# A change to a kernel

A Trainium2 kernel in raw Bass for eight cores. Each change is traced through the code before it is run; then its result is given, and at the end why.

## The inputs

From the reference program:

~~~python
D_MODEL = 1024
BATCH = 2
SEQ = 8192
DEPTH = 2
D_MIX = D_MODEL
HEAD_DIM = 64
N_HEADS = 8
N_KV_HEADS = 2
Q_PER_KV = N_HEADS // N_KV_HEADS
D_ATTN = N_HEADS * HEAD_DIM
D_KV = N_KV_HEADS * HEAD_DIM
WINDOW = 128
BLOCK = 128
N_GM_GROUPS = 8
GM_GROUP_DIM = 64
D_GM = N_GM_GROUPS * GM_GROUP_DIM
CHUNK = 128
D_IN = D_ATTN + 2 * D_KV + D_ATTN + 3 * D_GM
EPS = 1e-6
NEG_INF = -1e30
def setup_inputs(seed: int = 0) -> dict:
    key = jax.random.key(seed)
    ks = jax.random.split(key, 12)
    f32 = jnp.float32
    x = jax.random.normal(ks[0], (BATCH, SEQ, D_MODEL), f32)
    c = jax.random.normal(ks[1], (BATCH, D_MODEL), f32)
    w_ada = jax.random.normal(ks[2], (DEPTH, D_MODEL, 3 * D_MODEL), f32) * D_MODEL ** -0.5
    b_ada = jax.random.normal(ks[3], (DEPTH, 3 * D_MODEL), f32) * 0.02
    norm_gain = 1.0 + 0.01 * jax.random.normal(ks[4], (DEPTH, D_MODEL), f32)
    w_in = jax.random.normal(ks[5], (DEPTH, D_MODEL, D_IN), f32) * D_MODEL ** -0.5
    q_gain = 1.0 + 0.01 * jax.random.normal(ks[6], (DEPTH, HEAD_DIM), f32)
    k_gain = 1.0 + 0.01 * jax.random.normal(ks[7], (DEPTH, HEAD_DIM), f32)
    sink = jax.random.normal(ks[8], (DEPTH, N_HEADS), f32) * 0.5
    w_s = jax.random.normal(ks[9], (DEPTH, N_GM_GROUPS, CHUNK, CHUNK), f32) * (0.5 * CHUNK ** -0.5)
    b_s = 1.0 + 0.01 * jax.random.normal(ks[10], (DEPTH, N_GM_GROUPS, CHUNK), f32)
    w_out = jax.random.normal(ks[11], (DEPTH, D_MIX, D_MODEL), f32) * D_MIX ** -0.5
    return {"x": x, "c": c, "w_ada": w_ada, "b_ada": b_ada, "norm_gain": norm_gain,
            "w_in": w_in, "q_gain": q_gain, "k_gain": k_gain, "sink": sink,
            "w_s": w_s, "b_s": b_s, "w_out": w_out}
~~~

## The kernel

This version passes the check below. Parts that the changes do not touch are left out, as marked.

~~~python
import contextlib
import numpy as np
import ml_dtypes
import concourse.bass as bass
import concourse.mybir as mybir
from concourse.bass_utils import run_bass_kernel_spmd
F32 = mybir.dt.float32
BF16 = mybir.dt.bfloat16
AF = mybir.ActivationFunctionType
ALU = mybir.AluOpType
AX = mybir.AxisListType
D = 1024
SEQ = 8192
NCORES = 8
DEPTH = 2
D_IN = 2816
OWN = 16
NB = OWN + 4
NPAIR = 17
NCOL = 88
EPS = 1e-6
FAR = 262144.0
SECS = {"ga": (0, 512), "gg": (512, 512), "u": (1024, 512), "kv": (1536, 256), "vg": (1792, 512), "q": (2304, 512)}
class Queue:
    def __init__(self, h):
        self.h = h
        self.passed = {}
    def wait_ge(self, sem, value):
        if self.passed.get(sem, 0) < value:
            self.h.wait_ge(sem, value)
            self.passed[sem] = value
class Unit:
    def __init__(self, u, blocks, before):
        self.u, self.blocks, self.before = u, blocks, before
        self.n = len(blocks)
        self.w = self.n * 128
        self.upto = before + self.n
        self.mixed = blocks[0][0] != blocks[-1][0]
        self.layer = blocks[0][0]
        self.pair = None
        self.xslot = None
class Pair:
    def __init__(self, g, unit):
        self.g, self.unit = g, unit
        self.l = unit.layer
        self.b = [blk[1] for blk in unit.blocks]
def plan():
# ... lines 48 to 52 left out
    for n in units:
        if n.n == 2 and not n.mixed:
            n.pair = Pair(len(pairs), n)
            pairs.append(n.pair)
    slot = 0
    for n in units:
        if n.u not in (0, 10):
            n.xslot = slot % 4
            slot += 1
    return units, pairs
def _bc_last(ap, n):
    return bass.AP(tensor=ap.tensor, offset=ap.offset, ap=[list(x) for x in ap.ap] + [[0, n]])
def build_program():
    nc = bass.Bass("TRN2", target_bir_lowering=False)
    es = contextlib.ExitStack()
    def dram(name, shape, dt, kind):
        return nc.dram_tensor(name, list(shape), dt, kind=kind).ap()
    IN = "ExternalInput"
# ... lines 71 to 84 left out
    def sb(name, shape, dt):
        return es.enter_context(nc.sbuf_tensor("sb_" + name, list(shape), dt))
    def sem(name):
        return es.enter_context(nc.semaphore(name))
# ... lines 89 to 92 left out
    WA = sb("WA", [128, 8 * 2816], BF16)
    WB = sb("WB", [128, 8 * 768], BF16)
# ... lines 95 to 123 left out
    PT = [sb(f"PT{i}", [128, 512], BF16) for i in range(6)]
# ... lines 125 to 135 left out
    ps = [es.enter_context(nc.psum_tensor(f"ps{i}", [128, 512], F32)) for i in range(8)]
# ... lines 137 to 172 left out
    s_xsq, s_ml, s_ms, s_xr, s_tr, s_ht = (sem("s_" + n) for n in ("xsq", "ml", "ms", "xr", "tr", "ht"))
# ... lines 174 to 183 left out
    d_tr = sem("d_tr")
# ... lines 185 to 191 left out
    def norm_at(g):
        return {6: [9, 10], 7: [11], 8: [12, 13]}.get(g, [g + 3] if g < 6 else [g + 5] if g < 16 else [])
    def turn_at(g):
        us = {8: [11, 12]}.get(g, [g + 3] if g < 8 else [g + 4] if g < 16 else [])
        return [units[u] for u in us]
    def kv_at(g):
        us = {0: [], 8: [10, 11]}.get(g, [g + 2] if g < 8 else [g + 3])
        return [units[u] for u in us if u < len(units)]
    def at_step(g):
        p = [pairs[i] if 0 <= i < NPAIR else None for i in (g - 1, g, g + 1)]
        return p[0], p[1], p[2] if g else None
    def pe_turns(n):
        return sum(2 for m in units[:n.u + 1] if m.u not in by_dma)
    def turned(n):
        if n.u in by_dma:
            return d_tr, sum(16 * m.n for m in units[:n.u + 1] if m.u in by_dma)
        return s_tr, pe_turns(n)
    def kslot(n, i):
        return (n.u % 4) * 2 + i
    def kplace(n, i):
        return slice((n.u % 3) * 256 + i * 128, (n.u % 3) * 256 + (i + 1) * 128)
    def keys(p, i, r):
        return place[p.l, p.b[i] + r - 1]
    def done_with(n):
        return sum(p.unit.u <= n.u - 3 for p in pairs)
    def scored(n):
        return max([12 * p.g + (i * 2 + kv) * 3 + r + 1 for p in pairs for i in range(2) for kv in range(2)
                    for r in range(3) if keys(p, i, r)[0].u == n.u - 3], default=0)
    def nth_x(n):
        return sum(m.xslot == n.xslot and m.u not in early for m in units[:n.u + 1])
    def x_buf(n, i):
        if n.xslot is None:
            nth = {(0, 0): 1, (10, 0): 2, (10, 1): 3}[n.u, i]
            return xh, d_xh, 16 * nth
        if n.u in early:
            return xres[n.xslot][i], d_xe[n.u - 2][i], 16
        return xres[n.xslot][i], d_x[n.xslot][i], 16 * nth_x(n)
    def stored(n, i):
        return d_st[n.xslot][i], 16 * sum(m.xslot == n.xslot and m.pair is not None for m in units[:n.u + 1])
    def after(n):
        return next((m for m in units[n.u + 1:] if m.xslot == n.xslot), None)
    bA, bB, bC, bD = 0, 7, 1, 2
    def ada1_part(g, k):
        return (g - 2) * 2 + k if 2 <= g <= 4 else None
    def tensor_program():
        pe = Queue(nc.tensor)
        drained = [None] * 8
        def bank(i):
            if drained[i]:
                pe.wait_ge(*drained[i])
            return ps[i]
        def ada0():
# ... lines 244 to 247 left out
            for kc in range(8):
                pe.wait_ge(d_ada0[kc], 16)
                for dc in range(16):
                    m = nc.tensor.matmul(pada[:, dc:dc + 1], lhsT=ada0_st[kc][:, dc * 128:(dc + 1) * 128],
                                         rhs=cond_bf[:, kc:kc + 1], start=False, stop=(kc == 7 and dc == 15),
                                         skip_group_check=True)
            m.then_inc(s_ada0, 1)
            drained[0] = (s_adad, 1)
        def gate0(hf, bk):
            pe.wait_ge(s_condbc, 1)
            pg = bank(bk)
            for kc in range(8):
                pe.wait_ge(d_gate0[kc // 6], 16)
                m = nc.tensor.matmul(pg[:], lhsT=condbc[:, kc, :], rhs=gate0_st[kc][:, hf * 512:(hf + 1) * 512],
                                     start=(kc == 0), stop=(kc == 7))
            m.then_inc(s_g0, 1)
            drained[bk] = (s_adad, 2 + hf)
# ... lines 265 to 285 left out
        def turn(n, hf, bk):
            tb = bank(bk).bitcast(BF16)
            for c in range(4):
                for i in range(n.n):
                    pe.wait_ge(s_xr, n.before + i + 1)
                    m = nc.tensor.transpose(tb[:, c * 256 + i * 128:c * 256 + (i + 1) * 128],
                                            xr[i][:, (4 * hf + c) * 128:(4 * hf + c + 1) * 128], identb)
            m.then_inc(s_tr, 1)
            drained[bk] = (s_ht, 2 * n.u + hf + 1)
        def k_proj(n, bk):
            H = hT[n.u % 3]
            pk = bank(bk)
            parts = [(i, i + 1) for i in range(2)] if n.mixed else [(0, n.n)]
            for i0, i1 in parts:
                W = woff[n.blocks[i0][0], "kv"]
# ... lines 301 to 307 left out
        def k_norm(n, bk):
            pe.wait_ge(s_ksq, n.u + 1)
            nc.tensor.matmul(ps[bk][:, 256:256 + n.w], lhsT=BD, rhs=ksq[:, 0:n.w], start=True, stop=True
                             ).then_inc(s_kss, 1)
        def v_proj(n, bk):
            H = hT[n.u % 3]
            pv = bank(bk)
            for i in range(n.n):
                W = woff[n.blocks[i][0], "kv"]
                for kc in range(8):
                    m = nc.tensor.matmul(pv[:, i * 128:(i + 1) * 128], lhsT=H[:, kc, i * 128:(i + 1) * 128],
                                         rhs=W[:, kc, 128:256], start=(kc == 0), stop=(kc == 7))
            m.then_inc(s_vv, 1)
            drained[bk] = (s_va, n.u + 1)
        def project(p, sec, jp, bk, signal, freed):
            H = hT[p.unit.u % 3]
            W = woff[p.l, sec]
# ... lines 325 to 334 left out
        def vgm(p, i, bk):
            H = hT[p.unit.u % 3]
            W = woff[p.l, "vg"]
            pe.wait_ge(d_w["vg"], 16 * (p.l + 1))
            o = bank(bk)
            for kc in range(8):
                m = nc.tensor.matmul(o[:], lhsT=H[:, kc, i * 128:(i + 1) * 128], rhs=W[:, kc, :],
                                     start=(kc == 0), stop=(kc == 7))
            m.then_inc(s_vg, 1)
            drained[bk] = (s_vn, 2 * p.g + i + 1)
        def gmlp(p, i, bk):
            o = bank(bk)
            pe.wait_ge(d_wst[p.l], 16)
            pe.wait_ge(s_rb, DEPTH)
            nc.tensor.matmul(o[:], lhsT=Lb, rhs=Rb[:, p.l], start=True, stop=False, skip_group_check=True)
            pe.wait_ge(s_vn, 2 * p.g + i + 1)
            for gr in range(8):
                h = slice(64 * (gr % 2), 64 * (gr % 2) + 64)
                m = nc.tensor.matmul(o[h, (gr // 2) * 128:(gr // 2 + 1) * 128], lhsT=vn[i][:, gr * 64:(gr + 1) * 64],
                                     rhs=WsT[:, p.l, gr, :], start=False, stop=(gr == 7), skip_group_check=True)
            m.then_inc(s_gm, 1)
            drained[bk] = (s_ygm, 2 * p.g + i + 1)
        def q_norm(p, jp, bk):
            qss = bank(bk)
            pe.wait_ge(s_qsq, 2 * p.g + jp + 1)
            nc.tensor.matmul(qss[:], lhsT=BD, rhs=qsq[jp][:], start=True, stop=True).then_inc(s_qss, 1)
            drained[bk] = (s_tql, 2 * p.g + jp + 1)
# ... lines 362 to 392 left out
        def out(p, i, hf, bk):
            if p is None:
                return
            o = bank(bk)
            for c in range(8):
                pe.wait_ge(d_wo[hf], 16 * (p.l + 1))
                if c < 4:
                    pe.wait_ge(s_ya, 2 * p.g + i + 1)
                    y = yTa[i][:, c, :]
                else:
                    pe.wait_ge(s_ygm, 2 * p.g + i + 1)
                    y = yTm[:, c - 4, i * 128:(i + 1) * 128]
                m = nc.tensor.matmul(o[:], lhsT=y, rhs=Wout[:, hf, c, :],
                                     start=(c == 0), stop=(c == 7))
            m.then_inc(s_out, 1)
            drained[bk] = (s_oa, 4 * p.g + 2 * i + hf + 1)
        def step(g):
            prev, a, b = at_step(g)
            turns, kvs = turn_at(g), kv_at(g)
            score(a, 0, 0, 0)
            score(a, 0, 0, 1)
            project(a, "ga", 0, bA, s_ga, s_sg)
            project(a, "ga", 1, bB, s_ga, s_sg)
            project(a, "gg", 0, bC, s_gg, s_sgg)
            score(a, 0, 0, 2)
            project(a, "gg", 1, bD, s_gg, s_sgg)
            project(a, "u", 0, bA, s_u, s_ug)
            score(a, 0, 1, 0)
            out(prev, 1, 0, bB)
            k_proj(kvs[0], bC)
            ada1(g, 0, bA)
            weigh(a, 0, 0)
            vgm(a, 0, bD)
            score(a, 0, 1, 1)
            k_norm(kvs[0], bC)
            score(a, 0, 1, 2)
            out(prev, 1, 1, bA)
            if b:
                project(b, "q", 0, bB, s_q, s_qn)
            score(a, 1, 0, 0)
            weigh(a, 0, 1)
            v_proj(kvs[0], bC)
            project(a, "u", 1, bD, s_u, s_ug)
            gmlp(a, 0, bA)
            if b:
                q_norm(b, 0, bC)
            score(a, 1, 0, 1)
            score(a, 1, 0, 2)
            vgm(a, 1, bD)
            if b:
                project(b, "q", 1, bA, s_q, s_qn)
            ada1(g, 1, bC)
            score(a, 1, 1, 0)
            if turns and turns[-1].u not in by_dma:
                turn(turns[-1], 0, bC)
            score(a, 1, 1, 1)
            out(a, 0, 0, bB)
            score(a, 1, 1, 2)
            if b:
                q_norm(b, 1, bC)
            weigh(a, 1, 0)
            out(a, 0, 1, bD)
            if turns and turns[-1].u not in by_dma:
                turn(turns[-1], 1, bC)
            weigh(a, 1, 1)
            gmlp(a, 1, bB)
# ... lines 459 to 540 left out
            score(a, 0, 0, 2)
            vgm(a, 0, bC)
            score(a, 0, 1, 0)
            out(prev, 1, 0, bA)
            score(a, 0, 1, 1)
            weigh(a, 0, 0)
            k_proj(kvs[0], bB)
            score(a, 0, 1, 2)
            project(a, "u", 0, bD, s_u, s_ug)
            k_norm(kvs[0], bB)
            weigh(a, 0, 1)
            score(a, 1, 0, 0)
            score(a, 1, 0, 1)
            v_proj(kvs[0], bA)
            project(a, "u", 1, bD, s_u, s_ug)
            score(a, 1, 0, 2)
            gmlp(a, 0, bB)
            vgm(a, 1, bA)
            score(a, 1, 1, 0)
            out(prev, 1, 1, bC)
            score(a, 1, 1, 1)
            score(a, 1, 1, 2)
            weigh(a, 1, 0)
            weigh(a, 1, 1)
            out(a, 0, 0, bD)
            out(a, 0, 1, bB)
            gmlp(a, 1, bC)
            out(a, 1, 0, bA)
            out(a, 1, 1, bD)
        def eighth(g):
            prev, a, b = at_step(g)
            turns, kvs = turn_at(g), kv_at(g)
            score(a, 0, 0, 0)
            score(a, 0, 0, 1)
            project(a, "gg", 0, bA, s_gg, s_sgg)
            score(a, 0, 0, 2)
            project(a, "ga", 0, bB, s_ga, s_sg)
            project(a, "u", 0, bC, s_u, s_ug)
            project(a, "ga", 1, bD, s_ga, s_sg)
            project(a, "gg", 1, bA, s_gg, s_sgg)
            out(prev, 1, 0, bB)
            turn(turns[0], 0, bC)
            k_proj(kvs[0], bA)
            score(a, 0, 1, 0)
            weigh(a, 0, 0)
            score(a, 0, 1, 1)
            k_norm(kvs[0], bA)
            turn(turns[0], 1, bD)
            score(a, 0, 1, 2)
            out(prev, 1, 1, bB)
            score(a, 1, 0, 0)
            vgm(a, 0, bC)
            k_proj(kvs[1], bD)
            project(b, "q", 0, bA, s_q, s_qn)
            project(a, "u", 1, bB, s_u, s_ug)
            k_norm(kvs[1], bD)
            v_proj(kvs[0], bC)
            q_norm(b, 0, bB)
            weigh(a, 0, 1)
            score(a, 1, 0, 1)
            v_proj(kvs[1], bD)
            gmlp(a, 0, bB)
            vgm(a, 1, bC)
            score(a, 1, 0, 2)
            project(b, "q", 1, bA, s_q, s_qn)
            score(a, 1, 1, 0)
            turn(turns[-1], 0, bD)
            score(a, 1, 1, 1)
            weigh(a, 1, 0)
            out(a, 0, 0, bB)
            score(a, 1, 1, 2)
            q_norm(b, 1, bD)
            out(a, 0, 1, bC)
            turn(turns[-1], 1, bD)
            gmlp(a, 1, bB)
            weigh(a, 1, 1)
        pe.wait_ge(d_mats, 16)
        turn(units[0], 0, 1)
        turn(units[0], 1, 2)
        turn(units[1], 0, 7)
        turn(units[1], 1, 3)
        ada0()
        k_proj(units[0], 0)
        v_proj(units[0], 1)
        k_proj(units[1], 2)
        v_proj(units[1], 7)
        k_norm(units[0], 0)
        turn(units[2], 0, 5)
        turn(units[2], 1, 6)
        k_norm(units[1], 2)
        project(pairs[0], "q", 0, 3, s_q, s_qn)
        project(pairs[0], "q", 1, 4, s_q, s_qn)
        q_norm(pairs[0], 0, 1)
        k_proj(units[2], 0)
        q_norm(pairs[0], 1, 7)
        v_proj(units[2], 2)
        project(pairs[1], "q", 0, 5, s_q, s_qn)
        k_norm(units[2], 0)
        project(pairs[1], "q", 1, 6, s_q, s_qn)
        q_norm(pairs[1], 0, 1)
        q_norm(pairs[1], 1, 7)
        first(pairs[0], units[3])
        second(1)
        for g in range(2, 8):
            step(g)
        eighth(8)
        for g in range(9, NPAIR - 1):
            step(g)
        last(NPAIR - 1)
    def scalar_program():
        ac = Queue(nc.scalar)
        def square(gi):
            k = gi % 2
            if gi >= 2:
                ac.wait_ge(s_ml, gi - 1)
            for j, (n, i) in enumerate(groups[gi]):
                x, s, v = x_buf(n, i)
                ac.wait_ge(s, v)
                for m in units[max(n.u - 2, 0):n.u]:
                    ac.wait_ge(*turned(m))
                nc.scalar.activation(out=xr[i][:], in_=x[:], func=AF.Square, accum_out=ssb[k][:, j:j + 1]
                                     ).then_inc(s_xsq, 1)
        def scale(gi):
            k = gi % 2
            w = len(groups[gi])
            n, i = groups[gi][-1]
            ac.wait_ge(s_xsq, n.before + i + 1)
            ac.wait_ge(s_eps, 1)
            if gi >= 2:
                pn, pi = groups[gi - 2][-1]
                ac.wait_ge(s_xr, pn.before + pi + 1)
            nc.scalar.activation(out=msb[k][:, 0:w], in_=ssb[k][:, 0:w], func=AF.Ln, bias=eps_col[:, 0:1],
                                 scale=1.0 / D).then_inc(s_ml, 1)
            ac.wait_ge(s_ml, gi + 1)
            nc.scalar.activation(out=msb[k][:, 0:w], in_=msb[k][:, 0:w], func=AF.Exp, scale=-0.5).then_inc(s_ms, 1)
        def gate_attn(p, jp, bk):
            ac.wait_ge(s_ga, 2 * p.g + jp + 1)
            if p.g >= 2:
                ac.wait_ge(s_t, 2 * (p.g - 2) + 2)
            nc.scalar.activation(out=sg[p.g % 2][:, 2 * jp:2 * jp + 2, :],
                                 in_=ps[bk].rearrange("p (a b) -> p a b", a=2), func=AF.Silu).then_inc(s_sg, 1)
        def gate_gmlp(p, jp, bk):
            ac.wait_ge(s_gg, 2 * p.g + jp + 1)
            ac.wait_ge(s_ug, 2 * p.g)
            nc.scalar.activation(out=sgg[:, 2 * jp:2 * jp + 2, :], in_=ps[bk].rearrange("p (a b) -> p a b", a=2),
                                 func=AF.Silu).then_inc(s_sgg, 1)
        def k_square(n, bk):
            ac.wait_ge(s_pk, n.u + 1)
            ac.wait_ge(s_kss, n.u)
            nc.scalar.activation(out=ksq[:, 0:n.w], in_=ps[bk][:, 0:n.w], func=AF.Square).then_inc(s_ksq, 1)
        def k_scale(n, bk):
            ac.wait_ge(s_kss, n.u + 1)
            ac.wait_ge(s_kn, n.u)
            nc.scalar.activation(out=tk[:, 0:n.w], in_=ps[bk][:, 256:256 + n.w], func=AF.Ln, bias=eps_col[:, 0:1],
                                 scale=1.0 / 64).then_inc(s_tkl, 1)
            ac.wait_ge(s_tkl, n.u + 1)
            nc.scalar.activation(out=tk[:, 0:n.w], in_=tk[:, 0:n.w], func=AF.Exp, scale=-0.5).then_inc(s_tk, 1)
        def v_square(p, i, bk):
            n = 2 * p.g + i + 1
            ac.wait_ge(s_vg, n)
            ac.wait_ge(s_vred, n - 1)
            nc.scalar.activation(out=vsq[:], in_=ps[bk][:], func=AF.Square).then_inc(s_vsq, 1)
        def v_scale(p, i):
            n = 2 * p.g + i + 1
            ac.wait_ge(s_vred, n)
            nc.scalar.activation(out=ssv[i][:], in_=ssv[i][:], func=AF.Ln, bias=eps_col[:, 0:1],
                                 scale=1.0 / 64).then_inc(s_svl, 1)
            ac.wait_ge(s_svl, n)
            nc.scalar.activation(out=ssv[i][:], in_=ssv[i][:], func=AF.Exp, scale=-0.5).then_inc(s_sv, 1)
        def q_square(p, jp, bk):
            ac.wait_ge(s_q, 2 * p.g + jp + 1)
            ac.wait_ge(s_qss, 2 * p.g + jp - 1)
            nc.scalar.activation(out=qsq[jp][:], in_=ps[bk][:], func=AF.Square).then_inc(s_qsq, 1)
        def q_scale(p, jp, bk):
            n = 2 * p.g + jp + 1
            ac.wait_ge(s_qss, n)
            ac.wait_ge(s_far, 1)
            ac.wait_ge(s_qn, n - 2)
            nc.scalar.activation(out=tq[jp][:], in_=ps[bk][:], func=AF.Ln, bias=eps_col[:, 0:1],
                                 scale=1.0 / 64).then_inc(s_tql, 1)
            ac.wait_ge(s_tql, n)
            nc.scalar.activation(out=tq[jp][:], in_=tq[jp][:], func=AF.Exp, scale=-0.5).then_inc(s_tq, 1)
        def prob(p, i, kv, r):
            if p is None:
                return
            t = (i * 2 + kv) * 3 + r
            ac.wait_ge(s_sc, 12 * p.g + t + 1)
            ac.wait_ge(s_pv, 4 * p.g + 2 * i + kv - 1)
            nc.scalar.activation(out=PT[kv * 3 + r][:], in_=ps[3 + t % 2][:], func=AF.Exp).then_inc(s_pt, 1)
        def invert(p, i):
            if p is None:
                return
            n = 2 * p.g + i + 1
            ac.wait_ge(s_dd, 2 * n)
            nc.scalar.activation(out=rden[:], in_=rden[:], func=AF.Ln).then_inc(s_rl, 1)
            ac.wait_ge(s_rl, n)
            nc.scalar.activation(out=rden[:], in_=rden[:], func=AF.Exp, scale=-1.0).then_inc(s_rd, 1)
        def step(g):
            prev, a, b = at_step(g)
            kvs, norms = kv_at(g), norm_at(g)
            if norms and g not in (2, 7):
                square(norms[0])
            prob(a, 0, 0, 0)
            prob(a, 0, 0, 1)
            invert(prev, 1)
            if norms and g not in (2, 7):
                scale(norms[0])
            gate_attn(a, 0, bA)
            gate_attn(a, 1, bB)
            gate_gmlp(a, 0, bC)
            gate_gmlp(a, 1, bD)
            prob(a, 0, 0, 2)
            k_square(kvs[0], bC)
            prob(a, 0, 1, 0)
            v_square(a, 0, bD)
            k_scale(kvs[0], bC)
            v_scale(a, 0)
            prob(a, 0, 1, 1)
            prob(a, 0, 1, 2)
            if g in (2, 7):
                square(norms[0])
                scale(norms[0])
            if b:
                q_square(b, 0, bB)
            invert(a, 0)
            prob(a, 1, 0, 0)
            if b:
                q_scale(b, 0, bC)
            prob(a, 1, 0, 1)
            prob(a, 1, 0, 2)
            v_square(a, 1, bD)
            if b:
                q_square(b, 1, bA)
            prob(a, 1, 1, 0)
            v_scale(a, 1)
            prob(a, 1, 1, 1)
            if b:
                q_scale(b, 1, bC)
            prob(a, 1, 1, 2)
            if g == 6:
                square(10)
                scale(10)
        def first(a):
            prob(a, 0, 0, 0)
            prob(a, 0, 0, 1)
            prob(a, 0, 0, 2)
            prob(a, 0, 1, 0)
            prob(a, 0, 1, 1)
            gate_attn(a, 0, bD)
            gate_attn(a, 1, bA)
            gate_gmlp(a, 0, bC)
            gate_gmlp(a, 1, bB)
            prob(a, 0, 1, 2)
            prob(a, 1, 0, 0)
            prob(a, 1, 0, 1)
            v_square(a, 0, bD)
            prob(a, 1, 0, 2)
            v_square(a, 1, bA)
            v_scale(a, 0)
            v_scale(a, 1)
            invert(a, 0)
            prob(a, 1, 1, 0)
            square(3)
            scale(3)
            prob(a, 1, 1, 1)
            prob(a, 1, 1, 2)
        def second(g):
            prev, a, b = at_step(g)
            kvs, norms = kv_at(g), norm_at(g)
            prob(a, 0, 0, 0)
            prob(a, 0, 0, 1)
            gate_attn(a, 0, bD)
            prob(a, 0, 0, 2)
            invert(prev, 1)
            gate_attn(a, 1, bA)
            gate_gmlp(a, 0, bD)
            gate_gmlp(a, 1, bB)
            prob(a, 0, 1, 0)
            v_square(a, 0, bA)
            k_square(kvs[0], bC)
            v_scale(a, 0)
            prob(a, 0, 1, 1)
            prob(a, 0, 1, 2)
            square(norms[0])
            scale(norms[0])
            k_scale(kvs[0], bC)
            q_square(b, 0, bA)
            q_scale(b, 0, bC)
            prob(a, 1, 0, 0)
            prob(a, 1, 0, 1)
            prob(a, 1, 0, 2)
            invert(a, 0)
            prob(a, 1, 1, 0)
            v_square(a, 1, bD)
            prob(a, 1, 1, 1)
            q_square(b, 1, bA)
            v_scale(a, 1)
            prob(a, 1, 1, 2)
            q_scale(b, 1, bC)
        def last(g):
            prev, a, b = at_step(g)
            kvs = kv_at(g)
            prob(a, 0, 0, 0)
            prob(a, 0, 0, 1)
            invert(prev, 1)
            gate_gmlp(a, 0, bC)
            gate_attn(a, 0, bA)
            gate_attn(a, 1, bB)
            gate_gmlp(a, 1, bD)
            prob(a, 0, 0, 2)
            prob(a, 0, 1, 0)
            v_square(a, 0, bC)
            k_square(kvs[0], bB)
            prob(a, 0, 1, 1)
            prob(a, 0, 1, 2)
            k_scale(kvs[0], bB)
            prob(a, 1, 0, 0)
            v_scale(a, 0)
            prob(a, 1, 0, 1)
            invert(a, 0)
            prob(a, 1, 0, 2)
            v_square(a, 1, bA)
            prob(a, 1, 1, 0)
            prob(a, 1, 1, 1)
            prob(a, 1, 1, 2)
            v_scale(a, 1)
            invert(a, 1)
        def eighth(g):
            prev, a, b = at_step(g)
            kvs, norms = kv_at(g), norm_at(g)
            square(norms[0])
            prob(a, 0, 0, 0)
            scale(norms[0])
            prob(a, 0, 0, 1)
            invert(prev, 1)
            gate_gmlp(a, 0, bA)
            gate_attn(a, 0, bB)
            gate_gmlp(a, 1, bA)
            gate_attn(a, 1, bD)
            prob(a, 0, 0, 2)
            k_square(kvs[0], bA)
            prob(a, 0, 1, 0)
            prob(a, 0, 1, 1)
            k_scale(kvs[0], bA)
            square(13)
            v_square(a, 0, bC)
            prob(a, 0, 1, 2)
            scale(13)
            k_square(kvs[1], bD)
            v_scale(a, 0)
            q_square(b, 0, bA)
            k_scale(kvs[1], bD)
            q_scale(b, 0, bB)
            prob(a, 1, 0, 0)
            invert(a, 0)
            prob(a, 1, 0, 1)
            v_square(a, 1, bC)
            prob(a, 1, 0, 2)
            prob(a, 1, 1, 0)
            q_square(b, 1, bA)
            v_scale(a, 1)
            q_scale(b, 1, bD)
            prob(a, 1, 1, 1)
            prob(a, 1, 1, 2)
        ac.wait_ge(d_cols, 16)
        nc.scalar.activation(out=cond_bf[:], in_=ccol, func=AF.Silu).then_inc(s_cond, 1)
        nc.scalar.activation(out=es_sl[:], in_=sink_col, func=AF.Exp).then_inc(s_es, 1)
        for gi in (0, 1):
            square(gi)
            scale(gi)
        k_square(units[0], 0)
        square(2)
        scale(2)
        k_scale(units[0], 0)
        k_square(units[1], 2)
        k_scale(units[1], 2)
        q_square(pairs[0], 0, 3)
        q_square(pairs[0], 1, 4)
        q_scale(pairs[0], 0, 1)
        k_square(units[2], 0)
        q_scale(pairs[0], 1, 7)
        q_square(pairs[1], 0, 5)
        k_scale(units[2], 0)
        q_square(pairs[1], 1, 6)
        q_scale(pairs[1], 0, 1)
        q_scale(pairs[1], 1, 7)
        first(pairs[0])
        second(1)
        for g in range(2, 8):
            step(g)
        eighth(8)
        for g in range(9, NPAIR - 1):
            step(g)
        last(NPAIR - 1)
    def vector_program():
        ve = Queue(nc.vector)
        def normed(gi):
            for j, (n, i) in enumerate(groups[gi]):
                ve.wait_ge(s_ms, gi + 1)
                for m in units[max(n.u - 2, 0):n.u]:
                    ve.wait_ge(*turned(m))
                nc.vector.tensor_scalar(out=xr[i][:], in0=x_buf(n, i)[0][:], scalar1=msb[gi % 2][:, j:j + 1],
                                        scalar2=None, op0=ALU.mult).then_inc(s_xr, 1)
        def modulate(n, hf, bk):
            tb = ps[bk].bitcast(BF16)
            ve.wait_ge(s_gc, n.blocks[-1][0] + 1)
            if n.u >= 3:
                m = units[n.u - 3]
                ve.wait_ge(s_vv, m.u + 1)
                if m.pair:
                    ve.wait_ge(s_vg, 2 * m.pair.g + 2)
                    ve.wait_ge(s_u, 2 * m.pair.g + 2)
            if n.u in by_dma:
                ve.wait_ge(*turned(n))
            else:
                ve.wait_ge(s_tr, pe_turns(n) - 1 + hf)
            parts = [(i, i + 1) for i in range(2)] if n.mixed else [(0, n.n)]
            for c in range(4):
                for i0, i1 in parts:
                    l = n.blocks[i0][0]
                    kc = 4 * hf + c
                    to = hT[n.u % 3][:, kc, i0 * 128:i1 * 128]
                    x = nc.vector.tensor_scalar(
                        out=to, in0=to if n.u in by_dma else tb[:, c * 256 + i0 * 128:c * 256 + i1 * 128],
                        scalar1=Gc[:, l, kc:kc + 1], scalar2=adacol[:, l, kc:kc + 1], op0=ALU.mult, op1=ALU.add)
            x.then_inc(s_ht, 1)
        def k_place(n, bk):
            ve.wait_ge(s_pk, n.u + 1)
            ve.wait_ge(s_tk, n.u + 1)
            ve.wait_ge(s_kg8, 1)
            ve.wait_ge(s_kp, 2 * n.u)
            parts = [(i, i + 1) for i in range(2)] if n.mixed else [(0, n.n)]
            for i0, i1 in parts:
                l = n.blocks[i0][0]
                c = slice(i0 * 128, i1 * 128)
                x = nc.vector.scalar_tensor_tensor(out=Kn[:, c], in0=ps[bk][:, c], scalar=kg8[:, l:l + 1], in1=tk[:, c],
                                                   op0=ALU.mult, op1=ALU.mult)
            x.then_inc(s_kn, 1)
        def v_place(n, bk):
            ve.wait_ge(s_vv, n.u + 1)
            ve.wait_ge(s_pv, 4 * done_with(n))
            for i, (l, b) in enumerate(n.blocks):
                v0 = Vaug[:, kslot(n, i), 0, 0:64]
                to = bass.AP(tensor=v0.tensor, offset=v0.offset, ap=[list(v0.ap[0]), [192, 2], [1, 64]])
                x = nc.vector.tensor_scalar(out=to, in0=ps[bk][:, i * 128:(i + 1) * 128].rearrange(
                    "p (a e) -> p a e", a=2), scalar1=vmask[:, b:b + 1], scalar2=None, op0=ALU.mult)
            x.then_inc(s_va, 1)
        def gated_u(p, jp, bk):
            ve.wait_ge(s_u, 2 * p.g + jp + 1)
            ve.wait_ge(s_sgg, 2 * p.g + jp + 1)
            ve.wait_ge(s_ygm, 2 * p.g)
            nc.vector.tensor_tensor(out=ug[:, 2 * jp:2 * jp + 2, :], in0=ps[bk].rearrange("p (a b) -> p a b", a=2),
                                    in1=sgg[:, 2 * jp:2 * jp + 2, :], op=ALU.mult).then_inc(s_ug, 1)
        def v_reduce(p, i):
            n = 2 * p.g + i + 1
            ve.wait_ge(s_vsq, n)
            ve.wait_ge(s_vn, n - 2)
            nc.vector.tensor_reduce(out=ssv[i][:], in_=vsq[:].rearrange("p (g e) -> p g e", e=64), axis=AX.X,
                                    op=ALU.add).then_inc(s_vred, 1)
        def v_norm(p, i, bk):
            n = 2 * p.g + i + 1
            ve.wait_ge(s_sv, n)
            ve.wait_ge(s_gm, n - 2)
            nc.vector.tensor_tensor(out=vn[i].rearrange("p (g e) -> p g e", e=64),
                                    in0=ps[bk].rearrange("p (g e) -> p g e", e=64), in1=_bc_last(ssv[i][:], 64),
                                    op=ALU.mult).then_inc(s_vn, 1)
        def mixed(p, i, bk):
            ve.wait_ge(s_gm, 2 * p.g + i + 1)
            ve.wait_ge(s_ug, 2 * p.g + 2)
            ve.wait_ge(s_out, 4 * (p.g - 1) + 2 * i + 2)
            nc.vector.tensor_tensor(out=yTm[:, :, i * 128:(i + 1) * 128],
                                    in0=ps[bk].rearrange("p (a b) -> p a b", a=4),
                                    in1=ug[:, :, i * 128:(i + 1) * 128], op=ALU.mult).then_inc(s_ygm, 1)
        def q_place(p, jp, bk):
            n = 2 * p.g + jp + 1
            ve.wait_ge(s_q, n)
            ve.wait_ge(s_tq, n)
            ve.wait_ge(s_sc, 12 * (p.g - 1))
            for kv in range(2):
                half = slice(kv * 64, (kv + 1) * 64)
                x = nc.vector.scalar_tensor_tensor(
                    out=Qz[p.g % 2][kv][half, 2 * jp:2 * jp + 2, :].rearrange("p a b -> p (a b)"), in0=ps[bk][half],
                    scalar=qg_col[half, p.l:p.l + 1], in1=tq[jp][half], op0=ALU.mult, op1=ALU.mult)
            x.then_inc(s_qn, 1)
        def denominator(p, i, kv):
            if p is None:
                return
            d = slice(64 * (1 - kv), 64 * (1 - kv) + 64)
            o = slice(64 * kv, 64 * kv + 64)
            ve.wait_ge(s_pv, 4 * p.g + 2 * i + kv + 1)
            ve.wait_ge(s_ya, 2 * p.g + i)
            ve.wait_ge(s_es, 1)
            nc.vector.tensor_tensor(out=rden[o, :].rearrange("p (a b) -> p a b", a=4),
                                    in0=ps[5 + kv][d, :].rearrange("p (a b) -> p a b", a=4),
                                    in1=_bc_last(es_sl[d, p.l, :], 128), op=ALU.add).then_inc(s_dd, 1)
        def attend(p, i):
            if p is None:
                return
            n = 2 * p.g + i + 1
            ve.wait_ge(s_t, n)
            ve.wait_ge(s_out, 4 * (p.g - 1) + 2 * i + 2)
            for kv in range(2):
                h = slice(64 * kv, 64 * kv + 64)
                x = nc.vector.tensor_tensor(out=yTa[i][h], in0=ps[5 + kv][h, :].rearrange("p (a b) -> p a b", a=4),
                                            in1=rden[h, :].rearrange("p (a b) -> p a b", a=4), op=ALU.mult)
            x.then_inc(s_ya, 1)
        def out(p, i, hf, bk):
            if p is None:
                return
            n = 4 * p.g + 2 * i + hf + 1
            cols = slice(hf * 512, (hf + 1) * 512)
            xs = xres[p.unit.xslot][i][:, cols]
            ve.wait_ge(s_out, n)
            ve.wait_ge(s_adad, 3 if p.l == 0 else 9)
            nc.vector.tensor_tensor(out=ps[bk][:], in0=ps[bk][:], in1=gate_bc[:, p.l, cols], op=ALU.mult
                                    ).then_inc(s_om, 1)
            ve.wait_ge(s_om, n)
            nc.vector.tensor_tensor(out=xs, in0=ps[bk][:], in1=xs, op=ALU.add).then_inc(s_oa, 1)
        def ada1(g, k, bk):
            part = ada1_part(g, k)
            if part is None:
                return
            ve.wait_ge(s_ada1, 2 * part + 2)
            if part < 4:
                nc.vector.tensor_tensor(out=adacol[:, 1, 4 * part:4 * part + 4], in0=ps[bk][:, 0:4],
                                        in1=bada_col[:, 1, 4 * part:4 * part + 4], op=ALU.add).then_inc(s_adad, 1)
                if part == 3:
                    ve.wait_ge(s_adad, 7)
                    nc.vector.scalar_tensor_tensor(out=Gc[:, 1], in0=adacol[:, 1, 8:16], scalar=1.0, in1=ng_col[:, 1],
                                                   op0=ALU.add, op1=ALU.mult).then_inc(s_gc, 1)
            else:
                cols = slice((part - 4) * 512, (part - 3) * 512)
                ve.wait_ge(d_gbias[1], 16)
                nc.vector.tensor_tensor(out=gate_bc[:, 1, cols], in0=ps[bk][:], in1=gate_bc[:, 1, cols],
                                        op=ALU.add).then_inc(s_adad, 1)
        def gate0(hf, bk):
            ve.wait_ge(d_gbias[0], 16)
            ve.wait_ge(s_g0, hf + 1)
            cs = slice(hf * 512, (hf + 1) * 512)
            nc.vector.tensor_tensor(out=gate_bc[:, 0, cs], in0=ps[bk][:], in1=gate_bc[:, 0, cs], op=ALU.add
                                    ).then_inc(s_adad, 1)
        def far():
            ve.wait_ge(d_tab, 16)
            for kv in range(2):
                h = slice((1 - kv) * 64, (1 - kv) * 64 + 64)
                v = ec[h, 0:768].rearrange("p (v k) -> p v k", v=6)
                nc.vector.tensor_copy(
                    out=Kz[kv][h].rearrange("p v (s k) -> p v s k", s=6),
                    in_=bass.AP(tensor=v.tensor, offset=v.offset, ap=[list(v.ap[0]), list(v.ap[1]), [0, 6], list(v.ap[2])]))
                v = ec[h, 768:1024].rearrange("p (a q) -> p a q", a=4)
                for i in range(2):
                    x = nc.vector.tensor_copy(
                        out=Qz[i][kv][h].rearrange("p a (s q) -> p a s q", s=4),
                        in_=bass.AP(tensor=v.tensor, offset=v.offset,
                                    ap=[list(v.ap[0]), list(v.ap[1]), [0, 4], list(v.ap[2])]))
            x.then_inc(s_far, 1)
        def tables():
            ve.wait_ge(d_bs, 16)
            for l, st in enumerate((stg, stg2)):
                nc.vector.tensor_copy(out=Rb[:, l], in_=st).then_inc(s_rbh, 1)
                ve.wait_ge(s_rbh, l + 1)
                nc.vector.tensor_tensor(out=st[64:128], in0=st[64:128], in1=Rb[64:128, l], op=ALU.subtract
                                        ).then_inc(s_rbl, 1)
                ve.wait_ge(s_rbl, l + 1)
                nc.vector.tensor_copy(out=Rb[64:128, l], in_=st[64:128]).then_inc(s_rb, 1)
        def step(g):
            prev, a, b = at_step(g)
            turns, kvs, norms = turn_at(g), kv_at(g), norm_at(g)
            attend(prev, 1)
            if norms and g not in (2, 7):
                normed(norms[0])
            gated_u(a, 0, bA)
            out(prev, 1, 0, bB)
            ada1(g, 0, bA)
            v_reduce(a, 0)
            denominator(a, 0, 0)
            k_place(kvs[0], bC)
            v_norm(a, 0, bD)
            out(prev, 1, 1, bA)
            denominator(a, 0, 1)
            v_place(kvs[0], bC)
            if g in (2, 7):
                normed(norms[0])
            gated_u(a, 1, bD)
            mixed(a, 0, bA)
            attend(a, 0)
            if b:
                q_place(b, 0, bB)
            v_reduce(a, 1)
            ada1(g, 1, bC)
            if turns:
                modulate(turns[-1], 0, bC)
            v_norm(a, 1, bD)
            out(a, 0, 0, bB)
            if b:
                q_place(b, 1, bA)
            denominator(a, 1, 0)
            denominator(a, 1, 1)
            mixed(a, 1, bB)
            if turns:
                modulate(turns[-1], 1, bC)
            out(a, 0, 1, bD)
            if g == 6:
                normed(10)
        def first(a, n):
            v_reduce(a, 0)
            denominator(a, 0, 0)
            denominator(a, 0, 1)
            v_reduce(a, 1)
            v_norm(a, 0, bD)
            v_norm(a, 1, bA)
            attend(a, 0)
            gated_u(a, 0, bC)
            normed(3)
            gated_u(a, 1, bB)
            mixed(a, 0, bD)
            mixed(a, 1, bA)
            modulate(n, 0, bC)
            denominator(a, 1, 0)
            denominator(a, 1, 1)
            modulate(n, 1, bB)
        def second(g):
            prev, a, b = at_step(g)
            turns, kvs, norms = turn_at(g), kv_at(g), norm_at(g)
            gate0(0, bA)
            gated_u(a, 0, bC)
            attend(prev, 1)
            v_reduce(a, 0)
            gated_u(a, 1, bD)
            gate0(1, bB)
            denominator(a, 0, 0)
            v_norm(a, 0, bA)
            normed(norms[0])
            denominator(a, 0, 1)
            v_place(kvs[0], bB)
            k_place(kvs[0], bC)
            out(prev, 0, 0, bD)
            out(prev, 0, 1, bB)
            out(prev, 1, 0, bD)
            out(prev, 1, 1, bC)
            q_place(b, 0, bA)
            mixed(a, 0, bB)
            attend(a, 0)
            v_reduce(a, 1)
            modulate(turns[-1], 0, bC)
            v_norm(a, 1, bD)
            out(a, 0, 0, bB)
            q_place(b, 1, bA)
            denominator(a, 1, 0)
            denominator(a, 1, 1)
            mixed(a, 1, bB)
            modulate(turns[-1], 1, bC)
            out(a, 0, 1, bD)
        def last(g):
            prev, a, b = at_step(g)
            kvs = kv_at(g)
            attend(prev, 1)
            v_reduce(a, 0)
            out(prev, 1, 0, bA)
            denominator(a, 0, 0)
            gated_u(a, 0, bD)
            denominator(a, 0, 1)
            k_place(kvs[0], bB)
            v_place(kvs[0], bA)
            v_norm(a, 0, bC)
            gated_u(a, 1, bD)
            mixed(a, 0, bB)
            attend(a, 0)
            v_reduce(a, 1)
            out(prev, 1, 1, bC)
            denominator(a, 1, 0)
            denominator(a, 1, 1)
            v_norm(a, 1, bA)
            out(a, 0, 0, bD)
            attend(a, 1)
            mixed(a, 1, bC)
            out(a, 0, 1, bB)
            out(a, 1, 0, bA)
            out(a, 1, 1, bD)
        def eighth(g):
            prev, a, b = at_step(g)
            turns, kvs, norms = turn_at(g), kv_at(g), norm_at(g)
            normed(norms[0])
            gated_u(a, 0, bC)
            attend(prev, 1)
            out(prev, 1, 0, bB)
            modulate(turns[0], 0, bC)
            denominator(a, 0, 0)
            modulate(turns[0], 1, bD)
            k_place(kvs[0], bA)
            out(prev, 1, 1, bB)
            v_reduce(a, 0)
            normed(13)
            v_norm(a, 0, bC)
            gated_u(a, 1, bB)
            k_place(kvs[1], bD)
            v_place(kvs[0], bC)
            denominator(a, 0, 1)
            q_place(b, 0, bA)
            v_place(kvs[1], bD)
            mixed(a, 0, bB)
            attend(a, 0)
            v_reduce(a, 1)
            modulate(turns[-1], 0, bD)
            v_norm(a, 1, bC)
            out(a, 0, 0, bB)
            denominator(a, 1, 0)
            q_place(b, 1, bA)
            denominator(a, 1, 1)
            mixed(a, 1, bB)
            out(a, 0, 1, bC)
            modulate(turns[-1], 1, bD)
        nc.vector.memset(eps_col[:], EPS).then_inc(s_eps, 1)
        nc.vector.memset(zer[:], 0.0).then_inc(s_zer, 1)
        nc.vector.memset(gate_bc[:, :, 0:512], 0.0).then_inc(s_stg, 1)
        ve.wait_ge(d_cols, 16)
        nc.vector.tensor_scalar(out=kg8[:], in0=kg_col, scalar1=0.125, scalar2=None, op0=ALU.mult).then_inc(s_kg8, 1)
        normed(0)
        ve.wait_ge(s_cond, 1)
        ve.wait_ge(s_xr, units[0].upto)
        nc.vector.tensor_copy(out=condbc, in_=_bc_last(cond_bf[:], 128)).then_inc(s_condbc, 1)
        normed(1)
        far()
        tables()
        ve.wait_ge(s_ada0, 1)
        nc.vector.tensor_tensor(out=adacol[:, 0], in0=ps[0][:, 0:16], in1=bada_col[:, 0], op=ALU.add
                                ).then_inc(s_adad, 1)
        ve.wait_ge(s_adad, 1)
        nc.vector.scalar_tensor_tensor(out=Gc[:, 0], in0=adacol[:, 0, 8:16], scalar=1.0, in1=ng_col[:, 0],
                                       op0=ALU.add, op1=ALU.mult).then_inc(s_gc, 1)
        modulate(units[0], 0, 1)
        modulate(units[0], 1, 2)
        modulate(units[1], 0, 7)
        modulate(units[1], 1, 3)
        v_place(units[0], 1)
        normed(2)
        v_place(units[1], 7)
        k_place(units[0], 0)
        modulate(units[2], 0, 5)
        modulate(units[2], 1, 6)
        k_place(units[1], 2)
        q_place(pairs[0], 0, 3)
        q_place(pairs[0], 1, 4)
        v_place(units[2], 2)
        k_place(units[2], 0)
        q_place(pairs[1], 0, 5)
        q_place(pairs[1], 1, 6)
        first(pairs[0], units[3])
        second(1)
        for g in range(2, 8):
            step(g)
        eighth(8)
        for g in range(9, NPAIR - 1):
            step(g)
        last(NPAIR - 1)
    def gpsimd_program():
        po = Queue(nc.gpsimd)
        copies = [0]
        def load_sec(l, k):
            nc.gpsimd.dma_start(out=woff[l, k], in_=w_in[k][l]).then_inc(d_w[k], 16)
        def load_wout(l):
            for h in range(2):
                if l:
                    po.wait_ge(s_out, 35 + h)
                nc.gpsimd.dma_start(out=Wout[:, h], in_=w_out[l, h]).then_inc(d_wo[h], 16)
        def load_x(n):
            for i in range(2):
                x, landed, v = x_buf(n, i)
                b = n.blocks[i][1]
                nc.gpsimd.dma_start(out=x[:], in_=xin[b * 128:(b + 1) * 128, :]).then_inc(landed, 16)
        def load_ada1(pc):
            if pc >= 4:
                po.wait_ge(s_ada1, pc - 3)
            nc.gpsimd.dma_start(out=ada1_st[pc % 4], in_=ada1_d[:, pc]).then_inc(d_ada1[pc % 4], 16)
        def ones(n):
            po.wait_ge(s_pv, 4 * done_with(n))
            po.wait_ge(s_kp, copies[0])
            for i, (l, b) in enumerate(n.blocks):
                m = vmask[:, b:b + 1]
                x = nc.gpsimd.tensor_copy(
                    out=Vaug[:, kslot(n, i)].rearrange("p a e -> p (a e)")[:, 64:192],
                    in_=bass.AP(tensor=m.tensor, offset=m.offset, ap=[list(m.ap[0]), [0, 128]]))
            x.then_inc(s_vo, 1)
# ... lines 1324 to 1336 left out
        def weight(p, i):
            if p is None:
                return
            po.wait_ge(s_rd, 2 * p.g + i + 1)
            po.wait_ge(s_kp, copies[0])
            po.wait_ge(s_sg, 2 * p.g + 2)
            r = rden[:].rearrange("p (a b) -> p a b", a=4)
            nc.gpsimd.tensor_tensor(out=r, in0=r, in1=sg[p.g % 2][:, :, i * 128:(i + 1) * 128], op=ALU.mult
                                    ).then_inc(s_t, 1)
        def step(g):
            prev, a, b = at_step(g)
            kvs = kv_at(g)
            for n in kvs:
                ones(n)
            weight(prev, 1)
            if g == 8:
                po.wait_ge(s_ga, 18)
                load_sec(1, "ga")
                po.wait_ge(s_gg, 18)
                load_sec(1, "gg")
            if g == 9:
                load_wout(1)
            for n in kvs[:-1]:
                copy_k(n, 0)
                copy_k(n, 1)
            if g == 8:
                po.wait_ge(s_u, 18)
                load_sec(1, "u")
            if len(kvs) == 1:
                copy_k(kvs[0], 0)
                copy_k(kvs[0], 1)
            weight(a, 0)
            if len(kvs) == 2:
                copy_k(kvs[1], 0)
                copy_k(kvs[1], 1)
            if g == 1:
                po.wait_ge(s_g0, 2)
            if 1 <= g <= 3:
                for pc in range(4 * g - 4, 4 * g):
                    load_ada1(pc)
            if g == 4:
                po.wait_ge(s_ada1, 12)
                load_sec(1, "kv")
                load_sec(1, "q")
            if g == 8:
                po.wait_ge(s_vg, 18)
                load_sec(1, "vg")
# ... lines 1384 to 1408 left out
    def sync_program():
        sy = Queue(nc.sync)
        def load_x(n, i):
            l, b = n.blocks[i]
            x, s, v = x_buf(n, i)
            frm = xin
            if l == 1:
                frm = x1_d
                sy.wait_ge(*stored(*place[0, b]))
            nc.sync.dma_start(out=x[:], in_=frm[b * 128:(b + 1) * 128, :]).then_inc(s, 16)
        def store(p, i):
            if p is None:
                return
            b = p.b[i]
            to = x1_d[b * 128:(b + 1) * 128, :] if p.l == 0 else out_d[(b - 2) * 128:(b - 1) * 128, :]
            sy.wait_ge(s_oa, 4 * p.g + 2 * i + 2)
            nc.sync.dma_start(out=to, in_=xres[p.unit.xslot][i][:]).then_inc(d_st[p.unit.xslot][i], 16)
        def turn(n):
            m = units[n.u - 3]
            sy.wait_ge(s_vv, m.u + 1)
            if m.pair:
                sy.wait_ge(s_vg, 2 * m.pair.g + 2)
                sy.wait_ge(s_u, 2 * m.pair.g + 2)
            for i in range(n.n):
                sy.wait_ge(s_xr, n.before + i + 1)
                nc.sync.dma_start_transpose(out=hT[n.u % 3][:, :, i * 128:(i + 1) * 128], in_=xr[i][:]
                                            ).then_inc(d_tr, 16)
        def refill(p):
            n = after(p.unit) if p else None
            if n is None:
                return
            for i in range(n.n):
                sy.wait_ge(*stored(p.unit, i))
                load_x(n, i)
# ... lines 1443 to 1472 left out
        for s in range(4):
            for i in range(2):
                last = max((m for m in units if m.xslot == s and m.pair), key=lambda m: m.u)
                sy.wait_ge(*stored(last, i))
    tensor_program()
# ... lines 1478 to 1482 left out
def _host_constants():
# ... lines 1484 to 1486 left out
    E = np.zeros((128, 1024), np.float64)
# ... lines 1488 to 1497 left out
    E = E.astype(np.float32).astype(ml_dtypes.bfloat16)
# ... lines 1499 to 1506 left out
    return E, bd.astype(ml_dtypes.bfloat16), lb.astype(ml_dtypes.bfloat16), np.eye(128, dtype=np.float32)
_HEADS = [h for j in range(4) for h in (j, 4 + j)]
def _rows(w):
    s = w.shape
    return np.ascontiguousarray(np.moveaxis(w.reshape(s[:-2] + (8, 128, s[-1])), -3, -2))
def make_in_maps(x, c, w_ada, b_ada, norm_gain, w_in, q_gain, k_gain, sink, w_s, b_s, w_out):
# ... lines 1513 to 1535 left out
    for core in range(NCORES):
# ... lines 1537 to 1548 left out
        per += [np.tile(g.T, (2, 1)) for g in (q_gain, k_gain)]
# ... lines 1550 to 1555 left out
_CACHE = {}
def kernel(x, c, w_ada, b_ada, norm_gain, w_in, q_gain, k_gain, sink, w_s, b_s, w_out):
    in_maps = make_in_maps(x, c, w_ada, b_ada, norm_gain, w_in, q_gain, k_gain, sink, w_s, b_s, w_out)
    if "nc" not in _CACHE:
        _CACHE["nc"] = build_program()
    nc, _es = _CACHE["nc"]
    res = run_bass_kernel_spmd(nc, in_maps, core_ids=list(range(NCORES)))
    out = np.zeros((2, SEQ, D), np.float32)
    for core in range(NCORES):
        b = core // 4
        ci = core % 4
        out[b, ci * 2048:(ci + 1) * 2048] = res.results[core]["out"]
    return out
~~~

## The check

Each version is built for the chip and then run in the instruction-level simulator with its race detector on. The run must end, and the outputs must be finite and agree with the reference within bounds. A version can fail by a data race, a semaphore race, a deadlock, NaN or inf, wrong values, a read of memory that it has not written, or a refusal by the build. The simulator fills memory that was never written with NaN and refuses most reads of bytes that still belong to an earlier tile.

## Change 1, to the kernel above

~~~diff
--- before.py
+++ after.py
@@ -738,12 +738,12 @@
         def step(g):
             prev, a, b = at_step(g)
             kvs, norms = kv_at(g), norm_at(g)
-            if norms and g not in (2, 7):
+            if norms and g not in (2, 3, 7):
                 square(norms[0])
             prob(a, 0, 0, 0)
             prob(a, 0, 0, 1)
             invert(prev, 1)
-            if norms and g not in (2, 7):
+            if norms and g not in (2, 3, 7):
                 scale(norms[0])
             gate_attn(a, 0, bA)
             gate_attn(a, 1, bB)
@@ -757,7 +757,7 @@
             v_scale(a, 0)
             prob(a, 0, 1, 1)
             prob(a, 0, 1, 2)
-            if g in (2, 7):
+            if g in (2, 3, 7):
                 square(norms[0])
                 scale(norms[0])
             if b:
@@ -1107,7 +1107,7 @@
             prev, a, b = at_step(g)
             turns, kvs, norms = turn_at(g), kv_at(g), norm_at(g)
             attend(prev, 1)
-            if norms and g not in (2, 7):
+            if norms and g not in (2, 3, 7):
                 normed(norms[0])
             gated_u(a, 0, bA)
             out(prev, 1, 0, bB)
@@ -1119,7 +1119,7 @@
             out(prev, 1, 1, bA)
             denominator(a, 0, 1)
             v_place(kvs[0], bC)
-            if g in (2, 7):
+            if g in (2, 3, 7):
                 normed(norms[0])
             gated_u(a, 1, bD)
             mixed(a, 0, bA)
~~~

### Trace

1. The hunks, in order.
 - Scalar `step`, first two guards: `square(norms[0])` and `scale(norms[0])` no longer lead step 3. They touch xr, ssb, msb, s_xsq, s_ml and s_ms.
 - Scalar, third guard: in step 3 both run after `prob(a, 0, 1, 2)`, before `q_square(b, 0, bB)`.
 - Vector, first guard: `normed(norms[0])` leaves the place after `attend(prev, 1)`.
 - Vector, second guard: it runs after `v_place(kvs[0], bC)`, before `gated_u(a, 1, bD)`. It touches xr and s_xr. No PSUM bank or shape changes.

2. Numbers for step 3. `norm_at(3)` is [6], `turn_at(3)` is unit 6, `kv_at(3)` is unit 5; prev, a, b are pairs 2, 3, 4. `groups`, `by_dma` and `plan`'s unit list are left out. Since `first` is given `units[3]` beside `square(3)`, and norms and turns both advance as g + 3 here, group 6 is taken as unit 6.

3. Does either engine now lack its partner? Scalar and vector guards change to the same tuple in all four places. For g = 3 each of square, scale and normed is issued once; for g = 2, 4 or 7 nothing changes. Groups 5, 6, 7 stay in order on both queues, so s_ml, s_ms, s_xsq and s_xr counts keep their meaning.

4. Can xr be overwritten early? `square(6)` writes xr after `ac.wait_ge(*turned(m))` for units 4 and 5, by s_tr or d_tr. `normed` repeats those waits and needs `ve.wait_ge(s_ms, gi + 1)`, 7, which follows both squares through s_xsq and s_ml. Moving later weakens none of these explicit waits.

5. Are ssb[0] and msb[0] safe? `square(6)` waits s_ml >= 5, so group 4's Ln has read ssb. `scale(6)` waits s_xr for the last block of group 4, so its msb reader has finished. The Exp waits s_ml >= 7. Group 7 uses index 1; group 8 waits on group 6 by the same lines.

6. Can the residual tile collide? `normed` reads unit 6's xres. By `slot % 4`, with unit 0 skipped, units 3, 4 and 6 have slots 2, 3 and 1. Neighbouring `out(prev...)` writes slot 2 and `out(a...)` slot 3. `square` waits for the landing semaphore, and s_ms carries that to the vector engine.

7. Does the vector wait close a cycle? `normed(6)` needs scalar past `prob(a, 0, 1, 2)`, hence PE past `score(a, 0, 1, 2)`. PE work before that score, as printed, includes k_norm (s_ksq from scalar `k_square`, earlier), out(prev) on bB, ada1 on bA after gated_u(a, 0), and vgm on bD. Scalar `v_scale(a, 0)` needs `v_reduce(a, 0)`, and attend(prev, 1) stands first on vector. All the vector producers named precede the new `normed`. The bodies of `score`, `weigh` and `k_proj` are partly left out.

8. Does the scalar wait close one? `square(6)` needs unit 6's x. Its slot was unit 2's, pair 1, whose last outs are `out(prev, 1, ...)` of step 2, ahead of step 3's work. It also needs unit 5 turned; unit 5 was normed in step 2. The sync order is left out, but these prerequisites do not wait on step 3's later instructions.

9. What now waits behind the move? PE `q_norm(b, 0, bC)` needs s_qsq from `q_square(b, 0, bB)`, now behind scale(6). `scale(6)` waits only on scalar's own completions, s_eps and group 4's old s_xr, so q_square comes. PE `project(a, "u", 1, bD)` is freed by s_vn from `v_norm(a, 0, bD)`, before `normed`. `gated_u(a, 1)` and `mixed(a, 0)` follow later on vector, where `gmlp` into bA was freed by `out(prev, 1, 1, bA)`, also before.

10. Does the turn of unit 6 still meet its data? If by PE, turn waits `s_xr, n.before + i + 1` after `score(a, 1, 1, 0)`, long past normed in both queues. If by DMA, sync waits the same counts, and `modulate` waits d_tr. A sync wait lengthened here can delay a later refill, but `normed(6)` needs none of those.

11. Does a cached wait matter? `Queue.passed` is filled in emission order for one engine, so a wait formerly emitted by the early square is now emitted by whichever call needs it first.

12. Forecast: a pass. The riskiest access is the late xr overwrite beside unit 5's turn, closed by `ac.wait_ge(*turned(m))`; the cycle question is closed by the producers in step 7. What remains is the unseen sync order and `groups`.

Verdict before the run: it passes the check (chance of passing: 93 in 100).

### Result

The version passed the check. It also gave the right result on a Trainium2 chip.

## Why change 1 passed

A near version failed with a data race:

~~~text
RaceCondition: Single-core race (core 0)
WRITE(sb_xr0) without proper synchronization with prior op READ(sb_xr0) that updates d_tr to 80, but this WRITE only waited on d_tr >= 64. The prior op is SDMA packets on HWDGE queue of SP (qSPDynamicHW) engines 0,1,2,3,4,5,6,7,8,9,10,11,12,13,14,15 (#22 on engine 0).
Prior Instruction I-9151 :  SP DmaTransposeAnt out=[dt.bfloat16@sb_hT0_set:[[2048, 128], [256, 8], [1, 128]]] in=[dt.bfloat16@sb_xr0_set:[[1024, 128], [1, 1024]]] tile_src_rows=16 tile_src_cols=128  update:S[d_tr]+=16
[cut]
~~~

From that version to this one:

~~~diff
--- before.py
+++ after.py
@@ -739,10 +739,10 @@
             prev, a, b = at_step(g)
             kvs, norms = kv_at(g), norm_at(g)
-            if norms and g not in (2, 7):
+            if norms and g not in (2, 3, 7):
                 square(norms[0])
             prob(a, 0, 0, 0)
             prob(a, 0, 0, 1)
             invert(prev, 1)
-            if norms and g not in (2, 7):
+            if norms and g not in (2, 3, 7):
                 scale(norms[0])
             gate_attn(a, 0, bA)
@@ -1108,5 +1108,5 @@
             turns, kvs, norms = turn_at(g), kv_at(g), norm_at(g)
             attend(prev, 1)
-            if norms and g not in (2, 7):
+            if norms and g not in (2, 3, 7):
                 normed(norms[0])
             gated_u(a, 0, bA)
~~~

The change moves group 6's `square`, `scale` and `normed` in step 3. The easiest break is leaving one of the five guards behind, so that the work is issued twice or never. Here both early scalar guards and the early vector guard exclude 3, and both late guards include it, so each call is issued once per engine.

Single issue matters because of the next reader. `turn` on sync waits `sy.wait_ge(s_xr, n.before + i + 1)` and then reads `xr[i]` by DMA. `square` and `normed` protect that tile only against `units[max(n.u - 2, 0):n.u]`, which for unit 6 is units 4 and 5. Nothing in them waits for unit 6's own turn.

The near version kept `(2, 7)` in the early guards beside late guards that include 3, so group 6 ran twice. Its first pass satisfied the turn's `s_xr` wait. A repeated write of `xr[0]` then waited only `d_tr >= 64`, while the transpose into `sb_hT0_set` raises `d_tr` to 80. Since 6 % 3 is 0, that transpose is likely unit 6's block 0. The message is cut before it names the writing instruction; it is likely the second `square`, otherwise the second `normed`. The rule comes from the code and the message.

The trace in hindsight. The forecast was right. Step 3 decided it: one issue of each call is exactly what the near version lacked. Its "in all four places" is wrong: five guards change, three scalar and two vector; the conclusion stands.

Step 4 closed the other side, the turns of units 4 and 5. Step 12 ranked that overwrite as riskiest, whereas the near run raced with what is likely unit 6's own turn, which `turned(m)` does not cover.

Step 2 took group 6 as unit 6 by inference, and steps 7, 8 and 10 rested on left-out bodies and sync order. Step 7 calls the bodies of `score` and `weigh` partly left out, but neither is printed at all. The passing run settles the deadlock doubts there for this version. The `d_tr` message makes the DMA branch of step 10 the likely one.

To carry over. When guards move a call from an early to a late place in a step, count its issues per engine and step in every guard. The waits here protect the shared buffer from earlier units' readers, so a second issue races with the unit's own reader.
